# A change to a kernel

A Trainium2 kernel in raw Bass. Each change is traced through the code before it is run; then its result is given, and at the end why.

## The inputs

From the reference program:

~~~python
D_MODEL = 1024
BATCH = 1
SEQ = 512
DEPTH = 1
N_HEADS = 8
HEAD_DIM = 64
V_DIM = 2 * HEAD_DIM
ROPE_THETA = 10000.0
Q_BLOCK = 128
SSM_GROUP = 16
SSM_GROUPS = 32
SSM_WIDTH = SSM_GROUP * SSM_GROUPS
SSM_STATE = 64
DT_MIN = 0.001
DT_MAX = 0.1
D_FF = 2816
CONV_WIDTH = 3
EPS = 1e-6
QK_COLS = N_HEADS * 2 * HEAD_DIM
V_COLS = N_HEADS * V_DIM
GATE_COLS = 2 * D_MODEL
IN_COLS = 2 * QK_COLS + V_COLS + SSM_WIDTH + GATE_COLS
N_ATTN_HEADS = 8
ATTN_WIDTH = N_ATTN_HEADS * HEAD_DIM
DILATED_PATTERNS = ((128, 1), (512, 4), (2048, 16))
SPAN = 128
MAX_DILATION = 16
PAD_MULT = MAX_DILATION * SPAN
LRU_WIDTH = D_MODEL // 2
N_LRU_BLOCKS = 8
LRU_BLOCK = LRU_WIDTH // N_LRU_BLOCKS
CONV_WIDTH_2 = 4
LRU_C = 8.0
MIX_WIDTH = ATTN_WIDTH + LRU_WIDTH
IN_WIDTH = 3 * ATTN_WIDTH + 2 * LRU_WIDTH
D_FF_2 = 4 * D_MODEL
NORM_EPS = 1e-6
_drawn_inputs = setup_inputs
def setup_inputs(seed=0):
    out = dict(first_inputs(seed))
    for name, value in second_inputs(seed + 1).items():
        if name != "x":
            out[name + "_2"] = value
    return out
def setup_inputs(seed=0):
    import zlib
    import numpy as np
    out = dict(_drawn_inputs(seed))
    spreads = {}
    factors = {'q_norm_gain': 4.401,
     'k_norm_gain': 5.575,
     'lambda_q1': 64.0,
     'subln_gain': 3.762,
     'ssm_a_re': 64.0,
     'ssm_a_im': 32.296,
     'ssm_log_dt': 34.336,
     'ssm_b_re': 45.744,
     'ssm_b_im': 46.008,
     'ssm_c_re': 45.88,
     'ssm_c_im': 45.752,
     'b_glu': 49.986,
     'norm2_gain': 3.644,
     'conv_b': 3.052,
     'b_rgate_2': 64.0,
     'b_igate_2': 64.0,
     'mix_norm_pre_2': 7.285,
     'mix_norm_post_2': 8.0,
     'mlp_norm_pre_2': 8.0,
     'mlp_norm_post_2': 8.0,
     'conv_b_2': 8.0}
    for name, (base, spread) in spreads.items():
        noise = np.random.default_rng([zlib.crc32(name.encode()), seed]).standard_normal(out[name].shape)
        drawn = base * np.exp(spread * noise) if base else spread * noise
        out[name] = __import__('jax').numpy.asarray(drawn.astype(out[name].dtype))
    for name, factor in factors.items():
        out[name] = (out[name] * factor).astype(out[name].dtype)
    return out
~~~

## The kernel

This version passes the check below. Parts that the changes do not touch are left out, as marked.

~~~python
from contextlib import ExitStack
import concourse.bass as bass
from concourse import mybir
P = 128
T = 512
D = 1024
KT = D // P
HEADS = 8
QB = T // P
FF1 = 2816 // P
FF2 = 4096 // P
SSM_T = 512 // P
LANE_T = 2048 // P
PAIRS = 4
LRU_T = 512 // P
# ... lines 16 to 105 left out
def aux_order():
# ... lines 107 to 129 left out
    for t in range(LRU_T):
# ... lines 131 to 140 left out
    s += [("ffa", 0), ("ffa", 1)]
    return x, y, s
EXPS = {name: n for n, name in enumerate(u for u in aux_order()[2] if u[0] in ("s", "p"))}
XUSE, YUSE, SUSE = ({name: n for n, name in enumerate(names)} for names in aux_order())
def build(nc, weights, x_dram, consts, rope, masks, params, ssm_b, ssm_c, lru_w, out):
    with ExitStack() as ctx:
        def sb(name, shape, dt=F32, scope=ctx):
            return scope.enter_context(nc.sbuf_tensor(name, shape, dt))
        def sem(name):
            return ctx.enter_context(nc.semaphore(name))
        w_raw = sb("w_raw", [P, RING, KT, P])
        w_hi = sb("w_hi", [P, RING, KT, P], F32R)
        w_lo = sb("w_lo", [P, RING, KT, P], F32R)
        x_hi = sb("x_hi", [P, KT, T], F32R)
        x_lo = sb("x_lo", [P, KT, T], F32R)
        hid = sb("hid", [P, KT, T])
        with ExitStack() as s:
            pairs_r = sb("pairs_r", [P, 4, T], F32R, scope=s)
        pairs = sb("pairs", [P, 4, T])
        nrm, sqr = pairs[:, 0:2], pairs[:, 2:4]
        rstd = sb("rstd", [P, T])
        def small():
            at = SMALL
            for name, shape, dt, size in (("cst", [P, C_ROT], F32, 4 * C_ROT), ("msk", [P, N_MASK], BF16, 2 * N_MASK),
                                          ("prm", [P, N_PARAM], F32, 4 * N_PARAM), ("lam_t", [P, 8], F32, 32),
                                          ("lcf", [P, 8, LRU_T], F32, 128), ("soft", [P, 2, 8], F32, 64),
                                          ("blocks", [P, 2, P], F32R, 8 * P), ("gain_swapped", [P, 2], F32, 8)):
                yield nc.alloc_sbuf_tensor_at(name, shape, dt, offset=at)
                at += -(-size // 32) * 32
        cst, msk, prm, lam_t, lcf, soft, blocks, gain_swapped = small()
        with ExitStack() as first:
            gates = sb("gates", [P, 16, T], scope=first)
            with ExitStack() as s:
                mix_lo_high = sb("mix_lo_high", [P, 4, T], F32R, scope=s)
            with ExitStack() as s:
                sq_lo = sb("sq_lo", [P, 3, T], F32R, scope=s)
            y5 = sb("y5", [P, SSM_T, T], scope=first)
            with ExitStack() as s:
                gt = sb("gt", [P, 2, LANE_T, STEP + 1, GRP], scope=s)
                toep = sb("toep", [P, 2 * LANE_T, P], scope=s)
                e_sb = sb("e_sb", [P, 2, LANE_T, P], scope=s)
                lane = sb("lane", [P, 24, LANE_T], scope=s)
                pw = sb("pw", [P, 2, STEP + 1, LANE_T], scope=s)
                m16 = sb("m16", [P, GRP], scope=s)
                skip = sb("skip", [P, SSM_T, GRP], scope=s)
            with ExitStack() as s:
                rtab = sb("rtab", [P, 2, T], scope=s)
                kq_raw = sb("kq_raw", [P, 2, T], scope=s)
                kq_rs = sb("kq_rs", [P, 3, T], scope=s)
                rope_a = sb("rope_a", [P, T], scope=s)
                kq_rot = sb("kq_rot", [P, 2, T], scope=s)
                kk = sb("kk", [P, 2, T], scope=s)
                qq = sb("qq", [P, 2, T], scope=s)
                v_raw = sb("v_raw", [P, T], scope=s)
                with ExitStack() as s2:
                    g_hi = sb("g_hi", [P, SSM_T, T], F32R, scope=s2)
                    g_lo = sb("g_lo", [P, SSM_T, T], F32R, scope=s2)
                    s_hi = sb("s_hi", [P, SSM_T, T], F32R, scope=s2)
                    s_lo = g_lo
                vv = sb("vv", [P, 2, QB, P], scope=s)
                pr = sb("pr", [P, 2, 2, T], scope=s)
                pa = sb("pa", [P, 2, T], scope=s)
                pt = sb("pt", [P, QB, T], scope=s)
            o_split = sb("o_split", [P, 15, T], F32R, scope=first)
            mix_hi = sb("mix_hi", [P, KT, T], F32R, scope=first)
            mix_lo_low = sb("mix_lo_low", [P, 4, T], F32R, scope=first)
        with ExitStack() as s:
            act_hi = sb("act_hi", [P, 2, CHUNK, T], F32R, scope=s)
            act_lo = sb("act_lo", [P, 2, CHUNK, T], F32R, scope=s)
            cnv = sb("cnv", [P, 2, 2, T], scope=s)
            hsrc = sb("hsrc", [P, 2, T], scope=s)
            cu = sb("cu", [P, 2, T], scope=s)
        acc = sb("acc", [P, KT, T])
        with ExitStack() as s:
            mx2_hi = sb("mx2_hi", [P, KT, T], F32R, scope=s)
            mx2_lo = sb("mx2_lo", [P, KT, T], F32R, scope=s)
            xc = sb("xc", [P, LRU_T, T], scope=s)
            tt = sb("tt", [P, LRU_T, T], scope=s)
            lru_b = sb("lru_b", [P, 2, LRU_T, P], scope=s)
            kk2 = sb("kk2", [P, 2, T], scope=s)
# ... lines 221 to 230 stand in the diff
            rel = sb("rel", [P, T], scope=s)
            rstd_sq = sb("rstd_sq", [P, T], scope=s)
            nrm_t = sb("nrm_t", [P, T], scope=s)
            both = sb("both", [P, KT], scope=s)
        sq_sum = {n: rstd_sq if n == 5 else rstd for n in range(1, 7)}
        a5_hi, a5_lo = act2_lo[:, 1], act2_lo[:, 0]
        b_in = gates[:, 4:6, :].rearrange("p a t -> p (a t)").rearrange("p (s r m) -> p s r m", r=2, m=P)
        c_in = gates[:, 6:8, :]
        u_rows = pairs[:].rearrange("p a t -> p (a t)").rearrange("p (g c) -> p g c", c=NCH)
        mag_t = gates[:, 6:8, :].rearrange("p a t -> p (a t)").rearrange("p (n c) -> p n c", c=NCH)
        b_lane = hid[:, 4:6, :]
        c_eff = hid[:, 6, :].rearrange("p (r n c) -> p r n c", r=2, c=GRP)
        b_eff = hid[:, 7, :].rearrange("p (r n c) -> p r n c", r=2, c=GRP)
        turn_t = y5[:].rearrange("p a t -> p (a t)").rearrange("p (r n c) -> p r n c", r=2, c=NCH)
        e_lane = toep[:].rearrange("p (r n) m -> p r n m", r=2)
        gt_flat = gt[:].rearrange("p r n d c -> p (r n d c)")
        toep_flat = toep[:].rearrange("p g m -> p (g m)")
        e_flat = e_sb[:].rearrange("p r n m -> p (r n m)")
        vz = e_flat[:, 0:2 * LANE_T * NCH].rearrange("p (r n c) -> p r n c", r=2, c=NCH)
        v_m = e_flat[:, 2 * LANE_T * NCH:4 * LANE_T * NCH].rearrange("p (r n c) -> p r n c", r=2, c=NCH)
        y_tok = [a.rearrange("p (s m) -> p s m", s=STEP) for a in
                 (hid[:, 4:6, :].rearrange("p a t -> p (a t)"), hid[:, 6:8, :].rearrange("p a t -> p (a t)"))]
        states_t = turn_t
        kt = rstd[:].rearrange("p (s m) -> p s m", m=P)
        msk_raw = gates[:, 0:2, :].rearrange("p a t -> p (a t)")[:, 0:N_MASK]
        ones_first = gates[:, 2, 0:P]
        sq_first = gates[:, 8:16, :]
        sq_hi = [pairs_r[:, 2], pairs_r[:, 3], pairs_r[:, 0]]
        sq_full = nrm[:, 1]
        u_dram = nc.dram_tensor("u_dram", (2 * LANE_T, GRP, STEP, NCH), F32).ap()
# ... lines 261 to 273 left out
        px, py = psum("px", [P, T]), psum("py", [P, T])
# ... lines 275 to 281 left out
        py_full, py_free = sem("py_full"), sem("py_free")
# ... lines 283 to 297 left out
        sums_low, blocks_made = [sem("k_low"), sem("q_low"), sem("o_low")], sem("blocks_made")
        gelu_done, gate_done = sem("gelu_done"), sem("gate_done")
        act_c, dve_c = sem("act_c"), sem("dve_c")
        roped, maxed, combed, o_sq, o_done = (sem(n) for n in ("roped", "maxed", "combed", "o_sq", "o_done"))
# ... lines 302 to 304 left out
        xc_act, xc_done, la_done, tt_dve, tt_act, lru_h = (sem(n) for n in ("xc_act", "xc_done", "la_done", "tt_dve", "tt_act", "lru_h"))
        pv2_hi, cnv_done, gelu2_done, acc_done = sem("pv2_hi"), sem("cnv_done"), sem("gelu2_done"), sem("acc_done")
        ident = cst[:, C_ID:C_ID + P]
        ones = cst[:, C_ONES:C_ONES + P]
        block_ones = cst[:, C_BLK:C_BLK + P]
        mult = cst[:, C_MULT:C_MULT + T]
        ident_b = msk[:, M_ID:M_ID + P]
        def par(name, i=0):
            a, w = PARAMS[name]
            return prm[:, a + i:a + i + 1]
        def pars(name):
            a, w = PARAMS[name]
            return prm[:, a:a + w]
        def cc(i):
            return cst[:, i:i + 1]
# ... lines 320 to 332 left out
        fin_banks = [ps[0][:, 0], ps[0][:, 1], ps[1][:, 0], ps[1][:, 1], py[:], pg[TILE[("down2", 3, 6)] % 2][:]]
        block = ctx.enter_context(nc.Block())
        @block.sync
        def _(sp):
# ... lines 337 to 341 left out
            sp.dma_start(cst[:], consts[:, 0:C_ROT]).then_inc(c_landed, 16)
            sp.dma_start(prm[:], params).then_inc(p_landed, 16)
# ... lines 344 to 422 left out
        def _(pe):
# ... lines 424 to 458 left out
            def statistic(n, between=None):
                x_use(("stat", n))
                pe.wait_ge(sq_read, FIRST_ADDS + (KT - 2) * (n - 1))
                pe.matmul(px[:], ones, sq_sum[n][:], start=True, stop=False)
# ... lines 463 to 465 left out
                pe.matmul(px[:], ones, sqr[:, (KT - 1) % 2], start=False, stop=True).then_inc(px_full, 1)
# ... lines 467 to 477 left out
            pe.matmul(px[:, 0:2], ones, lam_t[:, 0:2], start=True, stop=True).then_inc(px_full, 1)
# ... lines 479 to 543 left out
                      10: [lambda: chunk_outputs(0), lambda: chunk_outputs(1)],
                      11: [lambda: output_turns(0), lambda: output_turns(1)]}
            for t in range(SSM_T):
                named(("u", t), XH, XL, first_split=SPLIT["norm1"] if t == 0 else None)
                if t == 0:
                    input_turns()
            for n, g in enumerate(GATES_FIRST):
                named(("gate", g), XH, XL)
                for step in behind.get(n, ()):
                    step()
            def scores(h, i):
                bank, w = s_use(("s", h, i)), P * (i + 1)
                pe.wait_ge(roped, 2 * h + 2)
                for c in range(2):
                    r = slice(64 * c, 64 * c + 64)
                    pe.matmul(bank[:, c, 0:w], qq[r, h % 2, P * i:P * i + P], kk[r, h % 2, 0:w], start=True, stop=False)
                for c in range(2):
                    last = pe.matmul(bank[:, c, P * i:w], ident_b, msk[:, M_TRI:M_TRI + P], start=False, stop=True)
                last.then_inc(ps_full, 1)
            def turn(h, i):
                bank = s_use(("t", h, i))
                pe.wait_ge(combed, 4 * h + i + 1)
                for j in range(i + 1):
                    last = pe.transpose(bank[:, 0, P * j:P * j + P], pa[:, i % 2, P * j:P * j + P], ident)
# ... lines 568 to 576 stand in the diff
                pe.matmul(px[:], blocks[:, 1], sq_hi[n], start=True, stop=False)
                pe.matmul(px[:], blocks[:, 1], sq_lo[:, n], start=False, stop=True).then_inc(px_full, 1)
            def glu(m):
                tile(UNIT[("glu", m // 2)], TILE[("glu", m)], *model(g_hi, g_lo), first_split=SPLIT["g"] if m == 0 else None,
                     ks=range(4), off=4 * (m % 2))
            def ssm(n):
                for m in (2 * n, 2 * n + 1):
                    tile(UNIT[("ssm", n)], TILE[("ssm", m)], *model(s_hi, s_lo),
                         first_split=SPLIT["s"] if m == 0 else None, ks=range(4), off=4 * (m % 2))
            named(("k", 0), XH, XL)
            for m in range(SSM_T):
                glu(m)
            named(("q", 0), XH, XL)
            for n in range(4):
                ssm(n)
                if n == 1:
                    pe.wait_ge(blocks_made, 1)
                    kq_sums(0, "k", 0)
            named(("v", 0), XH, XL)
            kq_sums(0, "q", 1)
            for h in range(1, HEADS + 2):
                g = h - 1
                attends = g < HEADS
                if h < HEADS:
# ... lines 601 to 616 left out
                if h >= 2:
# ... lines 618 to 621 left out
                    for j in range(QB):
                        last = pe.matmul(py[:, P * j:T], vv[:, h % 2, j, :], pt[:, j, P * j:T],
                                         start=j == 0, stop=j == QB - 1)
                    last.then_inc(py_full, 1)
# ... lines 626 to 695 left out
            def lru_gate(t):
                for c, (bank, use, full, name) in enumerate(((px, x_use, px_full, "rg"), (py, y_use, py_full, "ig"))):
# ... lines 698 to 702 left out
            for t in range(LRU_T):
                named(("xr", t), XH, XL, first_split=SPLIT["norm3"] if t == 0 else None, ahead_of=inside(3) if t == 0 else None)
                if t > 0:
                    lru_gate(t - 1)
            def scores2(j, i):
                bank, w = s_use(("p", j, i)), P * (i + 1)
                for c in range(2):
                    r = slice(64 * c, 64 * c + 64)
                    pe.matmul(bank[:, c, 0:w], qq2[r, j % 2, P * i:P * i + P], kk2[r, j % 2, 0:w], start=True, stop=False)
                for c in range(2):
                    last = pe.matmul(bank[:, c, 0:w], ident_b, msk[:, M_UNI + T - w:M_UNI + T], start=False, stop=True)
                last.then_inc(ps_full, 1)
            def turn2(j, i):
                bank = s_use(("t2", j, i))
                pe.wait_ge(combed, 4 * (HEADS + j) + i + 1)
                for c in range(2):
                    for b in range(i + 1):
                        last = pe.transpose(bank[:, c, P * b:P * b + P], pr2[:, i % 2, c, P * b:P * b + P], ident)
                last.then_inc(ps_full, 1)
            def values2(j, i):
                if i == 0:
                    y_use(("pv2", j))
                ps_read(pe, ("t2", j, i))
# ... lines 726 to 732 stand in the diff
            def value_turns(j):
                x_use(("vt2", j))
                evacuated(pe, ("v2", j))
                for b in range(QB):
                    last = pe.transpose(px[:, P * b:P * b + P], v_raw2[:, P * b:P * b + P], ident)
                last.then_inc(px_full, 1)
            for j in range(PAIRS + 1):
                g = j - 1
                if j < PAIRS:
                    named(("k2", j), XH, XL)
                    if j == 0:
                        lru_gate(LRU_T - 1)
                    if j == 1:
                        value_turns(0)
                if g >= 0:
                    evacuated(pe, ("k2", g))
                    evacuated(pe, ("q2", g))
                    scores2(g, 0)
                    scores2(g, 1)
                if j < PAIRS:
                    named(("q2", j), XH, XL)
                else:
                    named(("gr", 2), XH, XL)
# ... lines 756 to 791 left out
            def product(k):
                pe.wait_ge(fin_mul, k + 1)
                pe.matmul(fin_banks[k], ident, acc[:, k], start=False, stop=True).then_inc(fin_pe, 1)
# ... lines 795 to 804 left out
        def _(act):
            sent = {}
            def put(ins, s):
                ins.then_inc(s, 1)
                sent[s.name] = sent.get(s.name, 0) + 1
                return sent[s.name]
            def hi(u):
# ... lines 812 to 817 left out
                act.activation(w_hi[:, s], w_raw[:, s], ACT.Copy)
                put(act.activation(w_lo[:, s], w_raw[:, s], ACT.Copy, scale=-1.0), hi_done)
# ... lines 820 to 828 left out
            def py_ready(name):
                act.wait_ge(py_full, YUSE[name] + 1)
            def split_hi(group, k, dst, src):
                act.wait_ge(src_done, SRC[group] + k + 1)
                put(act.activation(dst, src, ACT.Copy), xhi_done)
            def square(n, k, src):
# ... lines 835 to 838 left out
                put(act.activation(sqr[:, k % 2], src, ACT.Square), sq_done)
# ... lines 840 to 849 left out
            for k in range(KT):
                act.wait_ge(x_landed[k // 2], 16)
                put(act.activation(sq_first[:, k], hid[:, k], ACT.Square), sq_done)
            act.wait_ge(w_landed[0], 16)
            put(act.activation(w_hi[:, 0], w_raw[:, 0], ACT.Copy), hi_done)
# ... lines 855 to 857 left out
            for k in range(KT):
                split_hi("norm1", k, x_hi[:, k], nrm[:, k % 2])
# ... lines 860 to 864 left out
            act.activation(lam_t[:, 2:4], px[:, 0:2], ACT.Exp).then_inc(px_free, 1)
# ... lines 866 to 868 left out
            put(act.activation(lcf[:, 1], lcf[:, 0], ACT.Exp, scale=-1.0), lane_act)
# ... lines 870 to 873 left out
            for t in range(SSM_T):
# ... lines 875 to 877 left out
                free(act.activation(hid[:, t].rearrange("p (s c) -> p s c", c=NCH), a.rearrange("p (c s) -> p s c", s=STEP),
                                    ACT.Copy), ("u", t))
                if t == 0:
                    for r in range(2):
                        act.activation(b_lane[:, r], ps_ready(act, ("bt", r))[:, 0, :], ACT.Copy)\
                            .then_inc(ps_free[SUSE[("bt", r)] % 2], 1)
            act.activation(blocks[:, 0], ones, ACT.Copy)
            act.activation(blocks[:, 1], block_ones, ACT.Copy).then_inc(blocks_made, 1)
# ... lines 886 to 888 left out
            for n, g in enumerate(GATES_FIRST):
                gate(g)
                if n in (2, 3):
                    for r in range(2):
                        use = (("er", n - 2), r)
                        act.activation(e_sb[:, r, LANE_T // 2 * (n - 2):LANE_T // 2 * (n - 1), :].rearrange("p n m -> p (n m)"),
                                       ps_ready(act, use)[:].rearrange("p a t -> p (a t)"), ACT.Copy)\
                            .then_inc(ps_free[SUSE[use] % 2], 1)
                if n == 6:
                    px_ready("kt")
                    act.activation(rstd[:], px[:], ACT.Copy).then_inc(px_free, 1)
                if n == 10:
                    for half in range(2):
                        use = ("y", half)
                        bank = ps_ready(act, use)
                        for h in range(2):
                            ins = act.activation(y_tok[half].rearrange("p s (w h c) -> p h w s c", h=2, c=GRP)[:, h],
                                                 bank[:, h, :].rearrange("p (w s c) -> p w s c", s=STEP, c=GRP), ACT.Copy)
# ... lines 907 to 917 left out
            for t in range(SSM_T):
                put(act.activation(g_hi[:, t], y5[:, t], ACT.Copy), xhi_done)
# ... lines 920 to 927 left out
            def exps1(h, i):
                if 4 * h + i >= 2:
                    act.wait_ge(combed, 4 * h + i - 1)
                exps(("s", h, i), pr[:, i % 2], P * (i + 1), i, soft, soft)
            def turned(h, i):
                w = P * (i + 1)
                bank = ps_ready(act, ("t", h, i))
                act.activation(pt[:, 0:i + 1, P * i:w], bank[:, 0, 0:w].rearrange("p (j q) -> p j q", q=P), ACT.Copy)\
                    .then_inc(ps_free[SUSE[("t", h, i)] % 2], 1)
            def kq_out(h, name, n, gain):
# ... lines 938 to 940 left out
                act.activation(sq_hi[n], a, ACT.Square)
                free(act.activation(kq_raw[:, n], a, ACT.Copy), (name, h))
            def head_root(use, n, eps, scale, ready):
                if use[0] == "ssq_o":
                    py_ready(use)
                    act.activation(kq_rs[:, n], py[:], ACT.Ln, bias=cc(eps), scale=scale).then_inc(py_free, 1)
# ... lines 947 to 957 left out
            def late_gate(g):
                ahead(("gate", g))
                free(act.activation(gates[:, g], done(("gate", g)), ACT.Copy), ("gate", g))
# ... lines 961 to 974 left out
            free(act.activation(v_raw[:], done(("v", 0)), ACT.Copy), ("v", 0))
            head_root(("ssq_q", 0), 1, C_EPS64, 1.0, rs_q)
            def o_high(h):
                if h == 0:
                    act.wait_ge(roped, 2 * HEADS)
                act.wait_ge(o_done, h + 1)
                put(act.activation(o_half(h, 0), hid[:, h], ACT.Copy), xhi_done)
            for h in range(1, HEADS + 2):
                g = h - 1
                attends = g < HEADS
                if h < HEADS:
                    ahead(("k", h))
                    kq_out(h, "k", 0, "kg")
                else:
                    late_gate(4 if h == HEADS else 7)
                if h >= 2:
                    turned(h - 2, 2)
                if attends:
                    px_ready(("vt", g))
                    act.activation(vv[:, g % 2], px[:].rearrange("p (j d) -> p j d", d=P), ACT.Copy).then_inc(px_free, 1)
                    exps1(g, 0)
                    exps1(g, 1)
                if h == HEADS + 1:
                    act.wait_ge(maxed, EXPS[("s", HEADS - 1, QB - 1)] + 1)
                    for o in (5, 6):
# ... lines 1000 to 1006 stand in the diff
                    kq_out(h, "q", 1, "qg")
                if h == HEADS:
                    late_gate(5)
                if attends:
                    turned(g, 0)
                if h == HEADS:
                    for o in range(2):
                        o_high(o)
                if h < HEADS:
                    head_root(("ssq_k", h), 0, C_EPS, 1.0 / 64, rs_k)
                if h >= 2:
                    if h >= 3:
                        act.wait_ge(o_done, h - 2)
                    head_root(("ssq_o", h - 2), 2, C_EPS, 1.0 / P, rs_o)
                if attends:
                    exps1(g, 2)
                    exps1(g, 3)
                if h < HEADS:
                    ahead(("v", h))
                    free(act.activation(v_raw[:], done(("v", h)), ACT.Copy), ("v", h))
                    head_root(("ssq_q", h), 1, C_EPS64, 1.0, rs_q)
                if h == HEADS:
                    for o in range(2, 5):
# ... lines 1030 to 1045 left out
            for m in range(KT):
# ... lines 1047 to 1049 left out
                split_hi("norm2", m, x_hi[:, m], nrm[:, m % 2])
            inverse_root(2, rstd)
            order = ffn_order(FF1)
            for kind, c in order:
# ... lines 1054 to 1072 left out
                    split_hi("act", b - 1, act_hi[:, c % 2, b - 1 - a], hsrc[:, (b - 1) % 2])
                else:
                    if (kind, c) == order[-1]:
                        ln_and_exp()
                    for m in range(KT):
                        ahead(("down", c, m))
                        if (kind, c) == order[-1]:
                            evacuated(act, ("down", c, m))
                            square(3, m, hid[:, m])
                            split_hi("norm3", m, x_hi[:, m], nrm[:, m % 2])
            act.dma_start(lru_b[:], lru_w).then_inc(l_landed, 16)
            inverse_root(3, rstd)
            def lru_gate(t):
                px_ready(("rg", t))
                act.activation(ra[:, t], px[:], ACT.Sigmoid, bias=par("b_r", t)).then_inc(px_free, 1)
                py_ready(("ig", t))
                act.activation(ii[:, t], py[:], ACT.Sigmoid, bias=par("b_i", t)).then_inc(py_free, 1)
            for t in range(LRU_T):
                ahead(("xr", t))
                evacuated(act, ("xr", t))
                put(act.activation(xc[:, t], sqr[:, t % 2], ACT.Identity, bias=par("cb2", t),
                                   scale=par("cw2", 12 + t)), xc_act)
                if t > 0:
                    lru_gate(t - 1)
# ... lines 1097 to 1103 stand in the diff
                if n >= 2:
                    ps_ready(act, ("t2", (n - 2) // 4, (n - 2) % 4))
                exps(("p", j, i), pr2[:, i % 2], P * (i + 1), i, soft2, None)
            def values2(j):
                px_ready(("vt2", j))
                act.activation(vv2[:], px[:].rearrange("p (b d) -> p b d", d=P), ACT.Copy).then_inc(px_free, 1)
            for j in range(PAIRS + 1):
                g = j - 1
                if j < PAIRS:
                    ahead(("k2", j))
                if j == 1:
                    values2(0)
                if j == 0:
                    lru_gate(LRU_T - 1)
                    for t in range(LRU_T):
                        px_read(act, ("rg", t))
# ... lines 1120 to 1127 stand in the diff
                if g >= 0:
                    turned2(g, 0)
                    exps2(g, 2)
                    exps2(g, 3)
                ahead(("v2", j) if j < PAIRS else ("gr", 3))
                if j == 0:
                    for t in range(LRU_T):
                        act.wait_ge(tt_dve, t + 1)
                        put(act.activation(tt[:, t], tt[:, t], ACT.Sqrt), tt_act)
                if g >= 0:
                    turned2(g, 2)
                if 0 < j < 3:
                    ahead(("gr", g))
                for t in GR_AT[j]:
                    evacuated(act, ("gr", t))
                    put(act.activation(sqr[:, t % 2], sqr[:, t % 2], ACT.Gelu_apprx_tanh), gelu2_done)
                for t in GR_AT[j]:
                    split_hi("rec", t, mx2_hi[:, 4 + t], nrm[:, t % 2])
                if g >= 0:
                    py_ready(("pv2", g))
                    put(act.activation(mx2_hi[:, g], py[:], ACT.Copy), pv2_hi)
                if 0 < j < PAIRS:
                    values2(j)
# ... lines 1151 to 1153 left out
            for m in range(KT):
                ahead(("out2", m))
                put(act.activation(x_hi[:, m], hid[:, m], ACT.Copy, scale=par("mlp_pre", m)), xhi_done)
                a = done(("out2", m))
                square(4, m, a)
                put(act.activation(a5_hi[:, m], a, ACT.Copy, scale=both[:, m:m + 1]), xhi_done)
                free(act.activation(acc[:, m], a, ACT.Copy), ("out2", m))
# ... lines 1161 to 1163 left out
            for k in range(KT):
                act.wait_ge(res_done, k + 1)
                put(act.activation(x_hi[:, k], hid[:, k], ACT.Copy, scale=par("mlp_pre", k)), xhi_done)
            order = ffn_order(FF2)
            for kind, c in order:
                a, b = chunks_of(FF2)[c]
                if kind == "up":
                    if c >= 2:
                        act.wait_ge(tile_done, TILE[("down2", c - 2, KT - 1)] + 1)
                    for i in range(a, b):
# ... lines 1174 to 1179 left out
                        split_hi("act2", i, act2_hi[:, c % 2, i - a], nrm[:, i % 2])
# ... lines 1181 to 1184 left out
                else:
                    if (kind, c) == order[-1]:
                        ln_and_exp()
                    for m in range(KT):
                        ahead(("down2", c, m))
                        if c == 0:
                            free(act.activation(acc[:, m], done(("down2", c, m)), ACT.Copy), ("down2", c, m))
                        if (kind, c) == order[-1]:
                            act.wait_ge(acc_done, m + 1)
                            square(6, m, acc[:, m])
            inverse_root(6, rstd)
            for k in range(ON_PE):
                act.wait_ge(fin_pe, k + 1)
                act.activation(hid[:, k], fin_banks[k], ACT.Copy).then_inc(fin_act, 1)
        @block.vector
        def _(dve):
            sent = {}
            def put(ins, s):
                ins.then_inc(s, 1)
                sent[s.name] = sent.get(s.name, 0) + 1
                dve.wait_ge(s, sent[s.name])
# ... lines 1206 to 1228 left out
            def scaled(group, m, gain, last=KT - 1):
                put(ts(nrm[:, m % 2], hid[:, m], par(gain, m), ALU.mult), src_done)
                for k in ([m - 1] if m > 0 else []) + ([m] if m == last else []):
                    split_lo(SPLIT[group] + k, x_lo[:, k], nrm[:, k % 2], x_hi[:, k])
# ... lines 1233 to 1240 left out
            tt_(lam_t[:, 0:1], lam4[:, 0:1], lam4[:, 1:2])
            put(tt_(lam_t[:, 1:2], lam4[:, 2:3], lam4[:, 3:4]), lam_dve)
            root_ready(1)
            for k in range(KT + 1):
                if k < KT:
                    put(stt(nrm[:, k % 2], hid[:, k], par("norm1", k), rstd[:]), src_done)
                if k > 0:
                    split_lo(SPLIT["norm1"] + k - 1, x_lo[:, k - 1], nrm[:, (k - 1) % 2], x_hi[:, k - 1])
            dve.wait_ge(m_landed, 16)
            link(dve.tensor_copy(msk[:], msk_raw))
# ... lines 1251 to 1254 left out
            link(ts(lcf[:, 0], pars("lru"), -1.0, ALU.mult))
            link(tt_(lcf[:, 0], lcf[:, 0], pars("lru"), ALU.max))
# ... lines 1257 to 1264 left out
            for n, name in enumerate(("kg", "qg")):
                for b in range(0, P, 64):
                    dve.tensor_copy(gain_swapped[b:b + 32, n:n + 1], par(name)[b + 32:b + 64])
                    last = dve.tensor_copy(gain_swapped[b + 32:b + 64, n:n + 1], par(name)[b:b + 32])
# ... lines 1269 to 1424 left out
            link(tt_(lam_t[:, 4:5], lam_t[:, 3:4], lam_t[:, 2:3], ALU.subtract))
            link(ts(lam_t[:, 5:6], lam_t[:, 4:5], -LAM_INIT, ALU.add))
            link(ts(lam_t[:, 6:7], par("subln"), 1.0 - LAM_INIT, ALU.mult))
            dve.wait_ge(lane_act, 4)
            link(ts(lcf[:, 2], lcf[:, 1], 2.0, ALU.add))
            link(dve.reciprocal(lcf[:, 2], lcf[:, 2]))
            link(tt_(lcf[:, 2], lcf[:, 2], lcf[:, 1]))
            link(tt_(lcf[:, 3], lcf[:, 2], lcf[:, 2]))
            link(ts(lcf[:, 4], lcf[:, 3], 1.0 / 17, ALU.mult))
            for n in (15, 13, 11, 9, 7, 5, 3):
                link(stt(lcf[:, 4], lcf[:, 4], 1.0 / n, lcf[:, 3], ALU.add, ALU.mult))
            link(stt(lcf[:, 4], lcf[:, 4], 1.0, lcf[:, 2], ALU.add, ALU.mult))
            link(ts(lcf[:, 5], pars("lru"), -1.0, ALU.mult, 0.0, ALU.max))
            link(stt(lcf[:, 5], lcf[:, 4], 2.0, lcf[:, 5], ALU.mult, ALU.add))
            link(ts(lcf[:, 6], lcf[:, 5], 8.0, ALU.mult))
            link(ts(lcf[:, 7], lcf[:, 5], -8.0, ALU.mult))
# ... lines 1441 to 1450 left out
            def combine(h, i):
                w, s = P * (i + 1), soft[:, i % 2]
                ps_read(dve, ("s", h, i))
                link(dve.reciprocal(s[:, 4:6], s[:, 2:4]))
                link(ts(s[:, 5:6], s[:, 5:6], lam_t[:, 5:6], ALU.mult))
# ... lines 1456 to 1468 left out
            def sums_rest(h, n, src):
                link(tt_(sq_full, src, src))
                put(tt_(sq_lo[:, n], sq_full, sq_hi[n].bitcast(F32), ALU.subtract), sums_low[n])
# ... lines 1472 to 1477 left out
            def rope_step(h, name, n, ready, dst):
# ... lines 1479 to 1481 left out
                link(stt(kq_rot[:, n], kq_rot[:, n], gain_swapped[:, n:n + 1], rtab[:, 1]))
# ... lines 1483 to 1485 left out
            def ssm_out(n):
                for m in (2 * n, 2 * n + 1):
                    free(tt_(mix(m), done(("ssm", m)), gates[:, 8 + m]), ("ssm", m))
            kq_rest(0, "k", 0)
            dve.wait_ge(r_landed, 16)
            ts(rtab[0:32, 1], rtab[0:32, 1], -1.0, ALU.mult)
            link(ts(rtab[64:96, 1], rtab[64:96, 1], -1.0, ALU.mult))
            ssm_out(0)
            kq_rest(0, "q", 1)
            ssm_out(1)
            ssm_out(2)
            rope_step(0, "k", 0, rs_k, kk)
            ssm_out(3)
            rope_step(0, "q", 1, rs_q, qq)
            for h in range(1, HEADS + 2):
                g = h - 1
                attends = g < HEADS
                if h >= 2:
                    turned(h - 2, 3)
                if h < HEADS:
                    kq_rest(h, "k", 0)
                if attends:
                    maximum(("s", g, 0), P, 0, soft)
# ... lines 1509 to 1515 stand in the diff
                if h < HEADS:
                    kq_rest(h, "q", 1)
                if h == HEADS:
                    for o in range(2):
                        o_low(o)
                if h == HEADS + 1:
                    for o in (5, 6):
                        o_low(o)
                if h >= 2:
                    py_read(dve, ("pv", h - 2))
                    dve.wait_ge(rs_o, h - 1)
                    put(stt(hid[:, h - 2], hid[:, h - 2], lam_t[:, 6:7], kq_rs[:, 2]), o_done)
                if attends:
                    maximum(("s", g, 2), 3 * P, 2, soft)
                    maximum(("s", g, 3), 4 * P, 3, soft)
                if h < HEADS:
                    rope_step(h, "k", 0, rs_k, kk)
                if attends:
                    combine(g, 2)
                    combine(g, 3)
                if h < HEADS:
                    rope_step(h, "q", 1, rs_q, qq)
                if h == HEADS:
# ... lines 1539 to 1541 left out
            for m in range(KT + 1):
                if m < KT:
                    if m in GATES_LAST:
                        dve.wait_ge(gate_done, m - GATES_LAST[0] + 1)
                    free(tt_(nrm[:, m % 2], done(("attn", m)), gates[:, m]), ("attn", m))
                    evacuated(dve, ("attn", m))
                    put(tt_(mix(m), mix(m), nrm[:, m % 2], ALU.add), src_done)
# ... lines 1549 to 1589 left out
                            add_squares(3, m - 1)
                            scaled("norm3", m, "mix_pre")
            root_ready(3)
            put(tt_(both[:], pars("mix_post"), pars("mlp_pre")), both_made)
            for t in range(LRU_T):
                free(tt_(sqr[:, t % 2], done(("xr", t)), rstd[:]), ("xr", t))
                dve.wait_ge(xc_act, t + 1)
                for d in (1, 2, 3):
                    put(stt(xc[:, t, d:T], sqr[:, t % 2, 0:T - d], par("cw2", 4 * (3 - d) + t), xc[:, t, d:T], ALU.mult,
                            ALU.add), xc_done)
            def lru_factor(t):
                dve.wait_ge(la_done, t + 1)
                link(tt_(nrm[:, t % 2], ra[:, t], ra[:, t]))
                put(stt(tt[:, t], nrm[:, t % 2], 1.0, tt[:, t], ALU.add, ALU.mult), tt_dve)
                py_read(dve, ("ig", t))
                link(tt_(ii[:, t], ii[:, t], xc[:, t]))
            def recurrence(t):
                dve.wait_ge(tt_act, t + 1)
                link(tt_(ii[:, t], ii[:, t], tt[:, t]))
                put(dve.tensor_tensor_scan(xc[:, t], ra[:, t], ii[:, t], 0.0, ALU.mult, ALU.add), lru_h)
            free(tt_(kk2[:, 0], done(("k2", 0)), rstd[:]), ("k2", 0))
            lru_factor(0)
            lru_factor(1)
            free(stt(qq2[:, 0], done(("q2", 0)), 0.125, rstd[:]), ("q2", 0))
# ... lines 1614 to 1623 stand in the diff
                for c in range(2):
                    link(dve.tensor_tensor_reduce(pr2[:, i % 2, c, 0:w], pr2[:, i % 2, c, 0:w], mult[:, T - w:T], 1.0, 0.0,
                                                  ALU.mult, ALU.add, s[:, 2 + c:3 + c]))
                link(dve.reciprocal(s[:, 4:6], s[:, 2:4]))
                ts(pr2[:, i % 2, 0, 0:w], pr2[:, i % 2, 0, 0:w], s[:, 4:5], ALU.mult)
                put(ts(pr2[:, i % 2, 1, 0:w], pr2[:, i % 2, 1, 0:w], s[:, 5:6], ALU.mult), combed)
# ... lines 1630 to 1636 stand in the diff
                free(tt_(sqr[:, t % 2], done(("gr", t)), rstd[:]), ("gr", t))
            for j in range(1, PAIRS + 1):
                g = j - 1
                if 1 < j < PAIRS:
                    free(tt_(kk2[:, j % 2], done(("k2", j)), rstd[:]), ("k2", j))
# ... lines 1642 to 1653 stand in the diff
                    maximum(("p", g, 3), 4 * P, 3, soft2)
                    combine2(g, 2)
                    combine2(g, 3)
                if j < PAIRS:
                    free(tt_(v_raw2[:], done(("v2", j)), rstd[:]), ("v2", j))
                if g >= 0:
                    turned2(g, 3)
                for t in GR_AT[j]:
                    if t != 2:
                        gr_out(t)
                for t in GR_AT[j]:
                    dve.wait_ge(gelu2_done, t + 1)
                    put(tt_(nrm[:, t % 2], xc[:, t], sqr[:, t % 2]), src_done)
                for t in GR_AT[j]:
                    split_lo(SPLIT["rec"] + t, mx2_lo[:, 4 + t], nrm[:, t % 2], mx2_hi[:, 4 + t])
                if g >= 0:
                    dve.wait_ge(pv2_hi, g + 1)
                    tt_(mx2_lo[:, g], py[:], mx2_hi[:, g].bitcast(F32), ALU.subtract).then_inc(py_free, 1)
                    py_read(dve, ("pv2", g))
            def gained_lo(n, dst, src, gain, hi_):
                dve.wait_ge(xhi_done, n + 1)
                put(stt(dst, src, gain, hi_.bitcast(F32), ALU.mult, ALU.subtract), xlo_done)
            for m in range(KT):
# ... lines 1677 to 1679 left out
                gained_lo(SPLIT["early"] + 2 * m + 1, a5_lo[:, m], acc[:, m], both[:, m:m + 1], a5_hi[:, m])
# ... lines 1681 to 1687 left out
            for m in range(KT):
                link(stt(nrm_t[:], acc[:, m], par("mix_post", m), rstd[:]))
# ... lines 1690 to 1696 left out
            for kind, c in order:
                a, b = chunks_of(FF2)[c]
                if kind == "up":
                    for i in range(a, b):
                        if i == 1:
                            sum_of_two(1)
                        if i < 2:
                            put(stt(nrm[:, i % 2], rel[:], 0.0, rel[:], ALU.max, ALU.mult), src_done)
                            dve.wait_ge(tile_done, TILE[("ff", 1)] + 1)
                        else:
                            evacuated(dve, ("ff", i))
                            put(tt_(nrm[:, i % 2], rel[:], rel[:]), src_done)
                        split_lo(SPLIT["act2"] + i, act2_lo[:, c % 2, i - a], nrm[:, i % 2], act2_hi[:, c % 2, i - a])
                        if 0 <= i - 2 < KT:
                            add_squares(5, i - 2)
                elif c > 0:
                    for m in range(KT):
# ... lines 1714 to 1716 left out
                        free(tt_(acc[:, m], acc[:, m], done(("down2", c, m)), ALU.add), ("down2", c, m))
                        if (kind, c) == order[-1]:
                            if m == 0:
                                root_ready(5)
                            put(tt_(acc[:, m], acc[:, m], rstd_sq[:]), acc_done)
            root_ready(6)
            for m in range(KT):
                put(stt(acc[:, m], acc[:, m], par("mlp_post", m), rstd[:]), fin_mul)
                if m >= ON_PE:
                    put(tt_(hid[:, m], hid[:, m], acc[:, m], ALU.add), fin_done)
# ... lines 1727 to 1775 left out
def _parameters(i):
# ... lines 1777 to 1807 left out
    lru = np.zeros((P, 2, LRU_T, P), np.float32)
# ... lines 1809 to 1830 left out
~~~

## The check

Each version is built for the chip and then run in the instruction-level simulator with its race detector on. The run must end, and the outputs must be finite and agree with the reference within bounds. A version can fail by a data race, a semaphore race, a deadlock, NaN or inf, wrong values, a read of memory that it has not written, or a refusal by the build. The simulator fills memory that was never written with NaN and refuses most reads of bytes that still belong to an earlier tile. The race detector takes semaphore waits and drains, with what follows from them, as order. Queue order serves between TensorE's matmuls and transposes, except in the row-tile case below; on another engine it does not order a compute instruction's write after an earlier compute instruction's read, whatever the distance. It also counts as data races, when nothing orders them, two engines on one PSUM bank and 32-partition quadrant, reads included; two matmuls from different row tiles of one tiling mode into one bank and quadrant; and two Pool instructions in which different Q7 cores both read or both write the same 16 partitions, the cores being counted from each operand's start partition. A wait on an engine's compute instruction covers its earlier compute instructions. Most reads of SBUF or PSUM bytes last written under another tensor's name are refused, padding included.

## Change 1, to the kernel above

~~~diff
--- before.py
+++ after.py
@@ -221,10 +221,11 @@
             qq2 = sb("qq2", [P, 2, T], scope=s)
             v_raw2 = sb("v_raw2", [P, T], scope=s)
             vv2 = sb("vv2", [P, QB, P], scope=s)
+            prob2 = sb("prob2", [P, 6, T], scope=s)
             soft2 = sb("soft2", [P, 2, 8], scope=s)
         ra, ii = acc[:, 0:4], acc[:, 4:8]
-        pr2 = acc[:, 0:4].rearrange("p (n c) t -> p n c t", c=2)
-        pt2 = acc[:, 4:8].rearrange("p (n c) (b q) -> p n c b q", c=2, q=P)
+        pr2 = prob2[:, 0:4].rearrange("p (n c) t -> p n c t", c=2)
+        pt2 = [a.rearrange("p c (b q) -> p c b q", q=P) for a in (prob2[:, 4:6], acc[:, 4:6])]
         with ExitStack() as s:
             act2_hi = sb("act2_hi", [P, 2, CHUNK, T], F32R, scope=s)
             act2_lo = sb("act2_lo", [P, 2, CHUNK, T], F32R, scope=s)
@@ -568,9 +569,13 @@
                 last.then_inc(ps_full, 1)
             def o_sums(h):
                 y_use(("ssq_o", h))
-                pe.wait_ge(sums_low[2], h + 1)
-                pe.matmul(py[:], blocks[:, 0], sq_hi[2], start=True, stop=False)
-                pe.matmul(py[:], blocks[:, 0], sq_lo[:, 2], start=False, stop=True).then_inc(py_full, 1)
+                if h == HEADS - 1:
+                    pe.wait_ge(o_sq, HEADS)
+                    pe.matmul(py[:], ones, nrm[:, 0], start=True, stop=True).then_inc(py_full, 1)
+                else:
+                    pe.wait_ge(sums_low[2], h + 1)
+                    pe.matmul(py[:], blocks[:, 0], sq_hi[2], start=True, stop=False)
+                    pe.matmul(py[:], blocks[:, 0], sq_lo[:, 2], start=False, stop=True).then_inc(py_full, 1)
             def kq_sums(h, name, n):
                 x_use(("ssq_" + name, h))
                 pe.wait_ge(sums_low[n], h + 1)
@@ -726,7 +731,7 @@
                 for b in range(i + 1):
                     for c in range(2):
                         r = slice(64 * c, 64 * c + 64)
-                        last = pe.matmul(py[r, P * i:P * i + P], vv2[:, b, r], pt2[:, i % 2, c, b, :],
+                        last = pe.matmul(py[r, P * i:P * i + P], vv2[:, b, r], pt2[i % 2][:, c, b, :],
                                          start=b == 0, stop=b == i)
                 if i == QB - 1:
                     last.then_inc(py_full, 1)
@@ -1000,7 +1005,7 @@
                         o_high(o)
                 if h >= 2:
                     py_ready(("pv", h - 2))
-                    put(act.activation(sq_hi[2], py[:], ACT.Square), o_sq)
+                    put(act.activation(sq_hi[2] if h <= HEADS else nrm[:, 0], py[:], ACT.Square), o_sq)
                     act.activation(hid[:, h - 2], py[:], ACT.Copy).then_inc(py_free, 1)
                 if h < HEADS:
                     ahead(("q", h))
@@ -1097,7 +1102,7 @@
             def turned2(j, i):
                 w = P * (i + 1)
                 bank = ps_ready(act, ("t2", j, i))
-                act.activation(pt2[:, i % 2, :, 0:i + 1, :], bank[:, :, 0:w].rearrange("p c (b q) -> p c b q", q=P), ACT.Copy)\
+                act.activation(pt2[i % 2][:, :, 0:i + 1, :], bank[:, :, 0:w].rearrange("p c (b q) -> p c b q", q=P), ACT.Copy)\
                     .then_inc(ps_free[SUSE[("t2", j, i)] % 2], 1)
             def exps2(j, i):
                 n = 4 * j + i
@@ -1120,8 +1125,6 @@
                         put(act.activation(tt[:, t], ra[:, t], ACT.Tanh, scale=lcf[:, 6, t:t + 1]), act_c)
                         put(act.activation(ra[:, t], ra[:, t], ACT.Exp, scale=lcf[:, 7, t:t + 1]), la_done)
                 if g >= 0:
-                    if g == 0:
-                        act.wait_ge(lru_h, LRU_T)
                     exps2(g, 0)
                     exps2(g, 1)
                 ahead(("q2", j) if j < PAIRS else ("gr", 2))
@@ -1509,7 +1512,7 @@
                     maximum(("s", g, 1), 2 * P, 1, soft)
                     combine(g, 0)
                     combine(g, 1)
-                if h >= 2:
+                if 2 <= h <= HEADS:
                     o_rest(h - 2)
                 if attends:
                     turned(g, 1)
@@ -1614,10 +1617,9 @@
             lru_factor(2)
             lru_factor(3)
             free(tt_(v_raw2[:], done(("v2", 0)), rstd[:]), ("v2", 0))
-            for t in range(3):
-                recurrence(t)
+            recurrence(0)
+            recurrence(1)
             free(tt_(kk2[:, 1], done(("k2", 1)), rstd[:]), ("k2", 1))
-            recurrence(3)
             def combine2(j, i):
                 w, s = P * (i + 1), soft2[:, i % 2]
                 ps_read(dve, ("p", j, i))
@@ -1630,7 +1632,7 @@
             def turned2(j, i):
                 w = P * (i + 1)
                 bank = ps_ready(dve, ("t2", j, i))
-                dve.tensor_copy(pt2[:, i % 2, :, 0:i + 1, :], bank[:, :, 0:w].rearrange("p c (b q) -> p c b q", q=P))\
+                dve.tensor_copy(pt2[i % 2][:, :, 0:i + 1, :], bank[:, :, 0:w].rearrange("p c (b q) -> p c b q", q=P))\
                     .then_inc(ps_free[SUSE[("t2", j, i)] % 2], 1)
                 ps_read(dve, ("t2", j, i))
             def gr_out(t):
@@ -1642,12 +1644,16 @@
                 if g >= 0:
                     maximum(("p", g, 0), P, 0, soft2)
                     maximum(("p", g, 1), 2 * P, 1, soft2)
+                    if g == 0:
+                        recurrence(2)
                     combine2(g, 0)
                     combine2(g, 1)
                 if 0 < j < PAIRS:
                     free(stt(qq2[:, j % 2], done(("q2", j)), 0.125, rstd[:]), ("q2", j))
                 if g >= 0:
                     turned2(g, 1)
+                    if g == 0:
+                        recurrence(3)
                     if j == PAIRS:
                         gr_out(2)
                     maximum(("p", g, 2), 3 * P, 2, soft2)
~~~

### Trace

1. The hunks in order.
 - Buffers: `prob2` [P,6,T] (12 KiB per partition) goes in before `soft2`. `pr2` moves from `acc[:,0:4]` to `prob2[:,0:4]`. `pt2` becomes a list: `prob2[:,4:6]` and `acc[:,4:6]`.
 - PE `o_sums`: head 7 takes one matmul `ones` × `nrm[:,0]` into `py`, waiting `o_sq` instead of `sums_low[2]`.
 - PE `values2`, ACT `turned2`, DVE `turned2`: indexing `pt2[i % 2]`.
 - ACT: the square of head 7 goes to `nrm[:,0]`. The wait `lru_h >= LRU_T` before `exps2(0,0)` goes.
 - DVE: `o_rest(7)` goes. `recurrence(2)` moves before `combine2(0,0)`, and `recurrence(3)` after `turned2(0,1)`.

2. Head 7's statistic. At h = 9, ACT runs `act.activation(sq_hi[2] if h <= HEADS else nrm[:, 0], py[:], ACT.Square)`. `sq_hi[2]` is `pairs_r[:,0]` and `nrm[:,0]` is `pairs[:,0]`, the same bytes under another name. This square is written and read as `pairs`, so the names agree. `o_sq` gets one increment per h = 2..9, eight in all, and `pe.wait_ge(o_sq, HEADS)` asks for 8. `blocks[:,0]` was an F32R copy of `ones`, so the sum is the same. Both operands are F32 in SBUF and the output is one bank, as in `statistic`.

3. Does anything still use those bytes when ACT writes them? Head 6's PE reads of `sq_hi[2]` end before its `py_full`, and ACT waits for that in `head_root(("ssq_o", 6), ...)` before its h = 9 square. DVE's read of `sq_hi[2]` for head 6 comes before `sums_low[2]`, which PE awaited. The next writer is DVE's `tt_(nrm[:, m % 2], ...)` at m = 0. It follows `dve.wait_ge(rs_o, h - 1)` with 8, hence ACT's read of `py`, hence PE's matmul. No gap.

4. Dropping `o_rest(7)`: its body is in left-out lines, in part. The visible follower `stt(hid[:, 7], ...)` waits `py_read` and `rs_o`. ACT's `Ln` for `rs_o` stands behind its copy into `hid[:,7]`, and a wait on an ACT compute instruction covers ACT's earlier compute instructions. `sums_low[2]` stops at 7 and PE no longer asks for 8.

5. The removed `lru_h` wait guarded `ra`, since `pr2` lay in `acc[:,0:4]`. `pr2` no longer touches `acc`. `pt2[1]` is `ii[:,0:2]`, and its writers are DVE's `turned2(g, 1)` and `(g, 3)`. `recurrence(0)` and `recurrence(1)`, the readers of `ii[:,0]` and `ii[:,1]`, finish earlier on DVE, since `put` waits on its own increment. `recurrence(2)` and `(3)` use `ii[:,2:4]`, which `pt2[1]` does not cover. ACT's `turned2` for i = 0, 2 writes `pt2[0]` in `prob2`.

6. Could the moved recurrences deadlock? `recurrence(2)` waits `tt_act` 3. ACT issues all four square roots at j = 0, before any `exps2`. DVE's `maximum` before it needs scores from PE, which need k2 and q2 of pair 0, evacuated earlier. `xc[:,t]` is consumed on DVE by the `gelu2_done` loop later in j = 1, after `recurrence(3)`. The order holds.

7. Coverage of `prob2`. For i = 1, w = 256: `exps` writes `pr2[:,1]` columns 0..255, and `turn2` reads blocks 0 and 1. `pt2[1]` blocks 0..1 are written and then read. For i = 3 all 512 columns. Each read is written first under its own name.

8. Which other names own `prob2`'s bytes? Scopes closed early give back their space (`mix_lo_high` and `y5` rely on it), so offsets can be counted from the byte after `rstd`. `acc` 0–16 KiB, `mx2_hi` 16–32, `mx2_lo` 32–48, `xc` 48–56, `tt` 56–64, `lru_b` 64–68, `kk2` 68–72, `qq2` 72–76, `v_raw2` 76–78, `vv2` 78–80. So `prob2` is at 80–92 KiB, and `soft2` moves from 80 to 92.

9. Space: the `first` scope needs gates 32 + y5 8 + o_split 30 + mix_hi 16 + mix_lo_low 8 = 94 KiB. The new top is 92 KiB + 64 bytes, below a height that already fits. The newest of the older tenants there, `mix_hi` and `mix_lo_low`, were last used before the first feed-forward, long ordered.

10. The next scope starts at 16 KiB again: `act2_hi` and `act2_lo` of 4·CHUNK KiB each, then `rel`, `rstd_sq`, `nrm_t` (2 KiB each), and `both` (32 bytes). CHUNK's definition is left out. `a5_hi, a5_lo = act2_lo[:, 1], act2_lo[:, 0]` are indexed by m = 0..7, so CHUNK is at least 8. `TILE[("down2", 3, 6)]` names chunk 3 among the last uses, and 32 tiles in four equal chunks give 8. With 8: `act2_hi` 16–48, `act2_lo` 48–80, `rel` 80–82, `rstd_sq` 82–84, `nrm_t` 84–86, `both` at 86 KiB. Only a larger CHUNK (9 puts `both` at 94) would clear `prob2`.

11. Is any of these live while `prob2` is? `rel`, `rstd_sq` and `nrm_t` show uses only after the recurrent part. `both` differs: `put(tt_(both[:], pars("mix_post"), pars("mlp_pre")), both_made)` runs right after `root_ready(3)`, before the LRU and pair attention. Its reader is later: `act.activation(a5_hi[:, m], a, ACT.Copy, scale=both[:, m:m + 1])` in the out2 loop. Before the change the scope ended at 80 KiB + 64 bytes, so `both` at 86 was untouched.

12. Now `prob2[:,3]` is 86–88 KiB, which is `pr2[:,1,1]`. `exps2(0, 1)` writes its columns 0..255, and columns 0..7 are exactly `both[:,0:8]`. Each pair writes it again at i = 1 and i = 3. No printed line rewrites `both` after that. At out2, m = 0, ACT reads `both[:,0:1]`, whose bytes were last written as `prob2`. The check refuses such a read. The accesses themselves are ordered, since ACT's first `exps2` follows DVE work issued after `both`, so no race is reported earlier.

13. Weighing: the statistic of head 7, the moved recurrences and the split `pt2` all close. The overlap of `prob2` with the early-written `both` is certain on every schedule if CHUNK is 8, which the printed indices favour but do not prove. The forecast is a refused read of `both` in the out2 loop.

Verdict before the run: it reads memory that it has not written, or goes out of bounds (chance of passing: 22 in 100).

### Result

The version read memory that it had not written, or went out of bounds.

~~~text
RuntimeError: Attempt to read data for sbuf tensor both (id: 74) accessed memory that's potentially conflicting with
  - prob2 (line 148, 
~~~

## Trying a fix

Step 12 found it, on step 10's layout: the refused read is of `both` (id 74), the conflicting tenant `prob2` (line 148, where the message is cut). `both` needs bytes outside `prob2` and the later scope; behind `soft2` it has them, with `prob2` kept.

~~~diff
--- before.py
+++ after.py
@@ -224,4 +224,5 @@
             prob2 = sb("prob2", [P, 6, T], scope=s)
             soft2 = sb("soft2", [P, 2, 8], scope=s)
+            both = sb("both", [P, KT], scope=s)
         ra, ii = acc[:, 0:4], acc[:, 4:8]
         pr2 = prob2[:, 0:4].rearrange("p (n c) t -> p n c t", c=2)
@@ -233,5 +234,4 @@
             rstd_sq = sb("rstd_sq", [P, T], scope=s)
             nrm_t = sb("nrm_t", [P, T], scope=s)
-            both = sb("both", [P, KT], scope=s)
         sq_sum = {n: rstd_sq if n == 5 else rstd for n in range(1, 7)}
         a5_hi, a5_lo = act2_lo[:, 1], act2_lo[:, 0]
~~~

`both` now lies at 92 KiB plus 64 bytes, clear of `prob2`; with CHUNK 8 the later scope ends at 86 KiB. The top is 92 KiB plus 96 bytes, under the 94 KiB of `first`. `rel`, `rstd_sq` and `nrm_t` still share bytes with `prob2`, but their printed uses come after its last reads. A hidden early use of them, or a race behind the removed `lru_h` wait, is the remaining risk. Chance of passing: 85 in 100.

The patched version passed the check.

The run confirms that `both` survives at its new place behind `soft2` and that no second fault was hidden in the simulator; the patched version was not run on a chip. The patch cures the fault: it adds no wait and gives up no part of the change. No printed line defines CHUNK, but the printed indices ask for at least 8, and with 9 or more `both` would have cleared `prob2`, so the first run's conflict leaves 8. No other printed tensor needs the same move: `rel`, `rstd_sq` and `nrm_t` are written later.

## Why change 1 failed

The deciding rule is the check's: most reads of SBUF or PSUM bytes last written under another tensor's name are refused, this one included. Before the change the earlier scope ended at 80 KiB plus 64 bytes, below `both`.

By the code, a chip would be harmed too (not run): attention values would serve as per-partition scales, giving wrong results.

The trace in hindsight. The forecast before the first run was right, and by the reported cause. Step 12 decided it, with the addresses of steps 8 and 10. CHUNK = 8 was inferred from the printed indices; the reported overlap, with step 10's lower bound of 8 and its note that 9 would clear `prob2`, bears that value out.

One remark in step 6 is false but harmless: it placed the `gelu2_done` loop's use of every `xc[:, t]` in j = 1. `GR_AT` is not printed, but `gr_out(2)` runs only at j = PAIRS, so the use of `xc[:, 2]` comes there. That is still after `recurrence(3)`, so the order holds.

Step 4 leaned on a partly left-out `o_rest`. The patched version keeps the head 7 statistic, the moved recurrences and the split `pt2`, so those doubts close for the simulator.

To carry over. When a tensor is added to a scope whose space a later scope reuses, compute the new top and compare it with every later-scope tensor that is written before the earlier scope's last use. Here a 32-byte table made early was the one tensor of its scope seen to be live while `prob2` was.
